# A change to a kernel

A Trainium2 kernel in raw Bass. Each change is traced through the code before it is run; then its result is given, and at the end why.

## The inputs

From the reference program:

~~~python
D_MODEL = 1024
BATCH = 1
SEQ = 256
DEPTH = 2
HEAD_DIM = 64
GDN_WIDTH = 3 * D_MODEL // 8
CONV_WIDTH = D_MODEL // 4
FOX_WIDTH = D_MODEL - GDN_WIDTH - CONV_WIDTH
MIX_WIDTH = GDN_WIDTH + CONV_WIDTH + FOX_WIDTH
GDN_HEADS = GDN_WIDTH // HEAD_DIM
FOX_HEADS = FOX_WIDTH // HEAD_DIM
GDN_SHORT_CONV = 4
GDN_CHUNK = 64
CONV_KERNEL = 31
FOX_BLOCK = 128
FFN_DENSE = ((8 * D_MODEL // 3 + 127) // 128) * 128
N_EXPERTS = 8
TOP_K = 2
FFN_EXPERT = 7 * D_MODEL // 2
MOE_BLOCK = 128
N_DENSE = (DEPTH + 1) // 2
N_MOE = DEPTH // 2
DEEPNORM_ALPHA = (2 * DEPTH) ** 0.25
DEEPNORM_BETA = (8 * DEPTH) ** -0.25
LN_EPS = 1e-5
NORM_EPS = 1e-6
IN_SIZES = (GDN_WIDTH, GDN_WIDTH, GDN_WIDTH, GDN_HEADS, GDN_HEADS, GDN_WIDTH,
            2 * CONV_WIDTH,
            FOX_WIDTH, FOX_WIDTH, FOX_WIDTH, FOX_HEADS)
IN_COLS = sum(IN_SIZES)
DEPTH_2 = 1
CHUNK = 64
Q_BLOCK = 128
A_HEADS = 8
A_HEAD_DIM = 64
A_WIDTH = A_HEADS * A_HEAD_DIM
IDX_HEADS = 4
IDX_DIM = 64
TOPK_MAX = 256
def setup_inputs(seed=0):
    out = dict(first_inputs(seed))
    for name, value in second_inputs(seed + 1).items():
        if name != "x":
            out[name + "_2"] = value
    return out
def setup_inputs(seed=0):
    import zlib
    import numpy as np
    out = dict(_drawn_inputs(seed))
    spreads = {}
    factors = {'gdn_norm_w': 3.026,
     'cnv_dw_b': 3.656,
     'cnv_ln_g': 3.473,
     'cnv_ln_b': 7.7,
     'ffn1_norm_2': 4.639,
     'mix_norm_2': 3.427,
     'a_q_gain_2': 8.0,
     'a_k_gain_2': 8.0,
     'ssm_lambda_re_2': 64.0,
     'ssm_lambda_im_2': 27.8,
     'ssm_log_dt_2': 30.232,
     'ssm_b_re_2': 39.816,
     'ssm_b_im_2': 40.448,
     'ssm_c_re_2': 40.36,
     'ssm_c_im_2': 39.4,
     'mem_norm_2': 8.0,
     'm_q_gain_2': 8.0,
     'm_k_gain_2': 8.0,
     'ffn2_norm_2': 7.118,
     'final_norm_2': 7.762,
     'rel_bias_2': 4.414}
    for name, (base, spread) in spreads.items():
        noise = np.random.default_rng([zlib.crc32(name.encode()), seed]).standard_normal(out[name].shape)
        drawn = base * np.exp(spread * noise) if base else spread * noise
        out[name] = jnp.asarray(drawn.astype(out[name].dtype))
    for name, factor in factors.items():
        out[name] = (out[name] * factor).astype(out[name].dtype)
    return out
~~~

## The kernel

This version passes the check below. Parts that the changes do not touch are left out, as marked.

~~~python
from contextlib import ExitStack
import numpy as np
import concourse.bass as bass
from concourse import mybir
F32 = mybir.dt.float32
F32R = mybir.dt.float32r
I32 = mybir.dt.int32
ALU = mybir.AluOpType
ACT = mybir.ActivationFunctionType
AX_X = mybir.AxisListType.X
P = 128
D = 1024
T = 256
TT = T // P
DT = D // P
DEPTH = 2
ALPHA = float((2 * DEPTH) ** 0.25)
LN_EPS, NORM_EPS = 1e-5, 1e-6
HD = 64
GW, CW, XW = 384, 256, 384
H = GW // HD
HP = H // 2
TAPS = 31
CHUNK = 64
FFN = 2816
E, FE = 8, 3584
CAP = P
FC = 256
RING = 6
# ... lines 30 to 39 left out
FFN_CHUNKS, MOE_CHUNKS = FFN // FC, FE // FC
# ... lines 41 to 44 left out
AH, IH, MH = 8, 4, 4
TOPK = 64
NS = 8
# ... lines 48 to 59 left out
R2_LDT, R2_FFN1, R2_MIX, R2_MEM, R2_FFN2, R2_LRE, R2_LIM, R2_D, ROWS2 = 0, 8, 16, 24, 32, 40, 48, 56, 58
TWO_PI = (6.28125, 0.0019350051879882812, 3.0199157663446e-07)
ROUND = 12582912.0
PI_F = 3.1415925
ARENA = 27672
R_GCONV, R_DW, R_DWB, R_MIX, ROWS1 = 0, 36, 98, 100, 108
# ... lines 66 to 70 left out
def shape_constants():
# ... lines 72 to 96 left out
    return {k: np.ascontiguousarray(v, dtype=np.float32) for k, v in t.items()}
def constant_offsets():
    at, out = 0, {}
    for k, v in shape_constants().items():
        out[k] = (at, v.shape[1])
# ... lines 102 to 109 stand in the diff
def stage(name):
    return [names.index(name) for names in ONCE if name in names][0] + 1
class Steps:
    def __init__(self, eng, sem):
        self.eng, self.sem, self.n = eng, sem, 0
    def do(self, ins):
        self.n += 1
        ins.then_inc(self.sem, 1)
    def settle(self):
        self.eng.wait_ge(self.sem, self.n)
class Ring:
# ... lines 121 to 123 left out
        self.before = None
    def slot(self, n):
        return self.data[:, (n + self.shift) % RING, :]
    def load(self, sp, n, dst, src, more=0):
        if n + 1 > RING or not isinstance(more, int):
            sp.wait_ge(self.used, n + 1 - RING + more)
# ... lines 130 to 136 left out
        for d, r in parts:
            sp.dma_start(d, r).then_inc(self.loaded[n % RING], 16)
    def halves(self, n):
        return 32 * (n // RING + 1)
    def arrived(self, eng, n, rounds=0):
        eng.wait_ge(self.loaded[n % RING], self.halves(n) + 32 * rounds)
class Gated:
    def __init__(self, sem, kind, ring, hi, lo, first, split_before, chunks, chunks_before, up_banks, y_banks, x, bufs):
        self.ring, self.hi, self.lo, self.n0, self.m0 = ring, hi, lo, first, split_before
# ... lines 146 to 162 left out
def two_block_kernel(nc, a, out):
    CO, CONST_W = constant_offsets()
    with ExitStack() as ctx:
# ... lines 166 to 179 left out
        def sem(name):
            if name not in S:
                S[name] = ctx.enter_context(nc.semaphore(name))
            return S[name]
        bank = [ctx.enter_context(nc.psum_tensor(f"bank{i}", [P, 512], F32)) for i in range(8)]
# ... lines 185 to 192 left out
        consts = sb("consts_sb", [P, CONST_W])
        def const(name, k=0, w=None):
            o, width = CO[name]
            w = w or width
            return consts[:, o + k * w:o + (k + 1) * w]
        ident, ones, half = const("ident"), const("ones"), const("half")
        ring_data = sb("ring_data", [P, RING, 8 * FC])
        ring = Ring(ring_data, [sem(f"loaded{i}") for i in range(RING)], sem("weights_used"), sem("weights_hi"), sem("weights_lo"))
        x = sb("x", [P, TT, D])
        actT = sb("actT", [P, DT, T])
        lnp = sb("lnp", [P, 2, D])
        prow = sb("prow", [P, DEPTH, P])
        pcol = sb("pcol", [P, DEPTH, P])
        hpar = sb("hpar", [P, DEPTH, 24])
        nrmw = sb("nrmw", [P, DEPTH, HD])
        cln = sb("cln", [P, DEPTH, 2, CW])
        router_sb = sb("router_sb", [P, DT, E])
        headg = sb("headg", [P, 4, HD])
# ... lines 211 to 272 left out
        yacc = ar(TT, D)
# ... lines 274 to 279 left out
        Ysb = ar(D)
        Pm, PG, PGT = ar(TT, CAP), ar(TT, CAP), ar(TT, P)
# ... lines 282 to 284 left out
        sm = Small()
# ... lines 286 to 288 left out
        bst, mv, std, rstd = sm(TT, 2, 6), sm(TT, 2), sm(TT), sm(TT)
# ... lines 290 to 294 left out
        prow2, pcol2 = prow[:, 0, :], pcol.rearrange("p a b -> p (a b)")
# ... lines 296 to 321 left out
        relb, relb_bc = over(AH), over(AH, P)
        braw, blk = over(2, NS, 16), over(2, NS, 32)
        craw, cd = over(2, 2, HD), over(2, 2, 2, HD)
        btmp = over(2, NS, 16)
# ... lines 326 to 331 left out
        bufs2 = ffn_buffers(2, at_bu + 3 * 8 * FC, cln.rearrange("p a b c -> p (a b c)").rearrange("p (s j c) -> p s j c", s=2, j=TT))
        final_g = qa.rearrange("p j c -> p (j c)")
        xT2_lo = split_parts("xT_lo2", "lnp", 0, DT, T)
        sm = Small(sm.at)
# ... lines 336 to 342 stand in the diff
            v = ap.unsqueeze(axis)
            shape = list(v.shape)
            shape[axis] = n
            return v.broadcast_to(shape)
# ... lines 347 to 364 left out
        ffn = Gated(sem, "ffn", ring, hi1, lo_slots, MIX_LOADS, 0, FFN_CHUNKS, 0, *dense_banks, (xT_hi, xT1_lo), bufs1)
        ffn1 = Gated(sem, "ffn", ring2, hi2, lo_slots, N_FFN1, 0, FFN_CHUNKS, FFN_CHUNKS, *dense_banks, (xT_hi, xT2_lo), bufs2)
        ffn2 = Gated(sem, "ffn", ring2, hi2, lo_slots, N_FFN2, FFN_LOADS, FFN_CHUNKS, 2 * FFN_CHUNKS, *dense_banks, (xT_hi, xT2_lo), bufs2)
        experts = Gated(sem, "moe", ring, hi1, lo_slots, n_moe, FFN_LOADS, MOE_CHUNKS, 0, [[4], [5]], [[6, 7]], (xg_hi, xg_lo), bufs1)
# ... lines 369 to 374 left out
        def _(sp):
            sp.dma_start(x[:, :, :], a["x"][0].rearrange("(j p) d -> p j d", p=P)).then_inc(sem("x_loaded"), 16)
            def mixer(l):
                n0 = (MIX_LOADS + FFN_LOADS) * l
                for m, (c, w, _) in enumerate(PROJ):
                    ring.load(sp, n0 + m, ring.slot(n0 + m)[:, 0:8 * w].rearrange("p (k c) -> p k c", k=DT), cols(a["w_in"][l], c, w))
                for m in range(OUT_LOADS):
                    n = n0 + len(PROJ) + m
                    ring.load(sp, n, ring.slot(n).rearrange("p (k c) -> p k c", k=DT), cols(a["w_out"][l], FC * m, FC))
            def up(f, w1, w3, c, at, r):
                for half in range(2):
                    n = f.n0 + at + half
                    f.ring.load(sp, n, f.ring.slot(n).rearrange("p (k c) -> p k c", k=4),
# ... lines 388 to 391 left out
            def first(f, w1, w3, w2, r=0):
                up(f, w1, w3, 0, 0, r)
# ... lines 394 to 422 left out
            sp.wait_ge(sem("npass_ready"), 1)
# ... lines 424 to 429 left out
            ring2.before = lambda n: sp.wait_ge(ring.used, npass * (E * MOE_LOADS) + (n_moe + n + 1 - RING))
# ... lines 431 to 448 left out
            sp.wait_ge(sem("x_done"), 1)
            sp.dma_start(out[0].rearrange("(j p) d -> p j d", p=P), x[:, :, :]).then_inc(sem("out_stored"), 16)
            sp.wait_ge(sem("out_stored"), 16)
# ... lines 452 to 472 stand in the diff
                    pool.wait_ge(sem("ln_done"), u)
                pool.dma_start(lnp[:, 0, :], a[g][u // 2].partition_broadcast(P)).then_inc(sem("lnp_loaded"), 16)
                pool.dma_start(lnp[:, 1, :], a[b][u // 2].partition_broadcast(P)).then_inc(sem("lnp_loaded"), 16)
            def mixer(l):
                pool.wait_ge(sem("logs_ready"), l + 1)
                for j in range(TT):
                    nc.gpsimd.tensor_tensor(four(GM[:, j]), bc(bc(const("gt64"), 1, HP), 1, 2), bc4(gs[:, j, 0:H], P), ALU.mult).then_inc(sem("masked_logs"), 1)
                    nc.gpsimd.tensor_tensor(four(GU[:, j]), bc(bc(const("le64"), 1, HP), 1, 2), bc4(gs[:, j, 0:H], P), ALU.mult).then_inc(sem("masked_logs"), 1)
                for j in range(TT):
                    nc.gpsimd.tensor_tensor(GF[:, j], bc(const("gt256", j, T), 1, H), bc(gs[:, j, H:2 * H], 2, T), ALU.mult).then_inc(sem("masked_forget"), 1)
# ... lines 483 to 485 left out
                for j in range(TT):
                    pool.wait_ge(sem("gdn_act"), 12 * l + 5 + 2 * (j + 1))
                    nc.gpsimd.tensor_tensor(DTm[:, j], DTm[:, j], bc(const("le64"), 1, H), ALU.mult).then_inc(sem("decay_causal"), 1)
                for n in range(LEVELS):
                    for j in range(TT):
# ... lines 491 to 496 left out
                        nc.gpsimd.tensor_tensor(Cl[n % 2][:, j], Lm[:, j], bc(const("lvl", n, P), 1, H), ALU.mult).then_inc(sem("coupling"), 1)
            for l in range(DEPTH):
# ... lines 499 to 504 stand in the diff
                pool.dma_start(prow2[r:r + n, :], a[k][0].rearrange("(t p) -> t p", p=P)).then_inc(ld, 16)
            for r, k in ((R2_LRE, "ssm_lambda_re_2"), (R2_LIM, "ssm_lambda_im_2")):
                pool.dma_start(prow2[r:r + NS, :], a[k][0].rearrange("(j q) p -> j (q p)", q=2)).then_inc(ld, 16)
            pool.dma_start(log_dt[0:NS, :], a["ssm_log_dt_2"][0].rearrange("(j q) -> j q", q=2)).then_inc(sem("dt_loaded"), 16)
            for i, k in enumerate(("a_q_gain_2", "a_k_gain_2", "m_q_gain_2", "m_k_gain_2")):
                pool.dma_start(headg[:, i, :], a[k][0].partition_broadcast(P)).then_inc(ld, 16)
            for i, k in enumerate(("ssm_b_re_2", "ssm_b_im_2")):
                pool.dma_start(braw[:, i], a[k][0].rearrange("(j q) p c -> (q p) j c", q=2)).then_inc(ld, 16)
            for i, k in enumerate(("ssm_c_re_2", "ssm_c_im_2")):
                pool.dma_start(craw[:, i], a[k][0].rearrange("(u g) c p -> (g c) u p", u=2)).then_inc(ld, 16)
# ... lines 515 to 522 stand in the diff
            while n < T:
                c_, s_ = bc(cn, 2, n), bc(sn, 2, n)
                st.settle()
                for dst, x0, x1, op in ((Ct, Ct, St, ALU.subtract), (St, St, Ct, ALU.add)):
                    y0, y1 = (t_[:, 0:NS * n].rearrange("p (j n) -> p j n", j=NS) for t_ in pw)
# ... lines 528 to 532 left out
                st.do(nc.gpsimd.tensor_tensor(t0, cn, sn, ALU.mult))
                st.do(nc.gpsimd.tensor_tensor(t1, sn, sn, ALU.mult))
                st.do(nc.gpsimd.tensor_tensor(q26[4], cn, cn, ALU.mult))
                st.settle()
                st.do(nc.gpsimd.tensor_tensor(cn, q26[4], t1, ALU.subtract))
# ... lines 538 to 544 stand in the diff
                pool.wait_ge(sem("toep_act"), h + 1)
                pool.dma_start(toep[h], tstage[:, h, :]).then_inc(sem("toep_stored"), 16)
            pool.wait_ge(sem("toep_stored"), 16 * AH)
            flat = toep.rearrange("h p c -> (h p c)")
            for j, (o, w) in enumerate(((0, P), (P, T))):
                first = 255 - P * j
# ... lines 551 to 553 left out
            pool.wait_ge(sem("dve_stage"), stage("keys_chosen"))
# ... lines 555 to 557 left out
            pool.dma_start(final_g, a["final_norm_2"][0].partition_broadcast(P)).then_inc(sem("final_gain"), 16)
        @block.tensor
        def _(pe):
# ... lines 561 to 572 left out
                    pe.wait_ge(sem("xT_act"), 2 * plain(u))
                    pe.wait_ge(sem("xT_dve"), 2 * plain(u))
            def mixer(l):
                n0 = (MIX_LOADS + FFN_LOADS) * l
# ... lines 577 to 589 stand in the diff
                        if m - 4 == GLUA_LOAD:
# ... lines 591 to 593 left out
                    wt = ring.slot(n0 + m)[:, 0:8 * w].rearrange("p (k c) -> p k c", k=DT)
# ... lines 595 to 599 left out
                    else:
                        for t in range(w // P):
# ... lines 602 to 607 stand in the diff
                    for q, lhs in enumerate((const("le64"), const("gt64"), const("inhalf", 0, P), const("inhalf", 1, P))):
# ... lines 609 to 611 left out
                for m in range(8):
# ... lines 613 to 616 left out
                    mm(bk(4 + (m + 1) % 4, 384), const("gt64") if tr else const("le64"), src, start=True, stop=True).then_inc(sem("gdn_psum"), 1)
# ... lines 618 to 739 left out
                transpose_x(3 * l + 2, x, (sem("ln_done"), 2 * l + 1))
# ... lines 741 to 760 left out
            def down(f, c, r=0):
# ... lines 762 to 765 left out
                for q in range(2):
                    for j in range(f.tiles):
                        t = slice(P * j, P * j + P)
                        for d in range(2):
                            cd = slice(512 * d, 512 * d + 512)
# ... lines 771 to 791 left out
            def moe():
# ... lines 793 to 812 left out
                def scatter(it):
                    pe.wait_ge(sem("ysb_ready"), it * 2 + 2)
                    pe.wait_ge(sem("pgT_ready"), it + 1)
                    pe.wait_ge(sem("moe_zeroed"), it + 1)
                    for j in range(TT):
                        for q in range(2):
                            mm(bank[2 * j + q][:, :], PGT[:, j, :], Ysb[:, 512 * q:512 * q + 512], start=True, stop=True).then_inc(sem("scatter_psum"), 1)
# ... lines 820 to 840 left out
            def prepare():
                pe.wait_ge(sem("params2_loaded"), 16 * 16)
# ... lines 843 to 849 stand in the diff
                    mm(bank[5 + h % 2][:, :], relb_bc[0:32, h, :], const("hot")[0:32, :], start=True, stop=True).then_inc(sem("toep_psum"), 1)
                transpose_x(T_MEM, memx, (sem("rms_done"), 2))
                actT_arrived(T_MEM)
                pe.wait_ge(sem("pcol_ready"), 2)
                for m in range(2):
                    ring2.arrived(pe, N_MEM + m)
                    wt = ring2.slot(N_MEM + m).rearrange("p (k c) -> p k c", k=DT)
                    for j in range(TT):
                        for k in range(DT):
# ... lines 859 to 865 stand in the diff
                        i = nc.tensor.transpose(bk(6, 2, 2, P)[:, g, r], cd[:, r, g].rearrange("p q c -> p (q c)"), ident)
                i.then_inc(sem("pe_stage"), 1)
                pe.wait_ge(sem("dve_stage"), stage("mk_normed"))
# ... lines 869 to 917 left out
                pe.wait_ge(sem("dve_stage"), stage("heads_normed"))
# ... lines 919 to 928 left out
                pe.wait_ge(sem("dve_stage"), stage("states_ready"))
# ... lines 930 to 1002 left out
                pe.wait_ge(sem("act_stage"), stage("ys_ready"))
# ... lines 1004 to 1020 left out
            transpose_x(3, x, (sem("ln_done"), 2))
# ... lines 1022 to 1031 left out
            pe.wait_ge(sem("act_stage"), stage("mkT_act"))
# ... lines 1033 to 1037 left out
        def _(act):
            def a_(o, i, f, inc, **kw):
                nc.scalar.activation(o, i, f, **kw).then_inc(sem(inc), 1)
# ... lines 1041 to 1089 left out
            def norm_std(u):
                act.wait_ge(sem("ln_var"), u + 1)
                a_(std[:, 0:TT], mv[:, :, 1], ACT.Sqrt, "ln_std", bias=LN_EPS)
            def mixer(l):
# ... lines 1094 to 1101 stand in the diff
                    b = m % 4
                    if kind == "tokA":
# ... lines 1104 to 1112 left out
                    elif kind == "fqk":
                        t = (c - C_FQ) // P
                        nq = min(max(3 - t, 0), 2)
                        if nq:
                            a_(fqk[:, t:t + nq, :], bk(b, 2, T)[:, 0:nq], ACT.Copy, "proj_act" if nq == 2 else "act_steps", scale=HD ** -0.5)
                        if nq < 2:
# ... lines 1119 to 1124 stand in the diff
                a_(lg1[:, :, :], lg1[:, :, :], ACT.Ln, "act_gate", bias=1.0)
                a_(beta[:, :, :], tokA[:, :, 6:12], ACT.Sigmoid, "act_gate")
# ... lines 1127 to 1181 left out
            def moe():
# ... lines 1183 to 1192 left out
                def expert(it, is_last):
# ... lines 1194 to 1205 left out
                    act.wait_ge(ring.used, r * 6 + n_moe + MOE_LOADS)
# ... lines 1207 to 1213 left out
            def rms(u, src, ready):
# ... lines 1215 to 1217 left out
                act.wait_ge(sem("rms_sq"), TT * (u + 1))
                a_(r2[:, :], ss2[:, :], ACT.Sqrt, "rms_std", scale=1.0 / D, bias=NORM_EPS)
# ... lines 1220 to 1229 stand in the diff
                    a_(tstage[:, h, :], bank[5 + h % 2][:, :], ACT.Copy, "toep_act")
                act.wait_ge(sem("mem_loaded"), 16)
# ... lines 1232 to 1236 left out
                act.wait_ge(sem("dve_stage"), stage("mk_sumsq"))
                a_(rq[:, 0:TT * MH], ssq[:, 0:TT * MH], ACT.Sqrt, "act_stage", scale=1.0 / HD, bias=NORM_EPS)
                act.wait_ge(sem("pe_stage"), stage("mkT_psum"))
                a_(mkT[:, :, :], bk(4, 2, T), ACT.Copy, "act_stage")
            def branches():
                def project(m):
                    c, w, kind = PROJ2[m]
                    act.wait_ge(ring2.used, N_PROJ2 + m + 1)
# ... lines 1245 to 1251 stand in the diff
                        a_(kiT, bank[b][:, 0:T], ACT.Copy, "act_steps")
                        a_(wi[:, :, :], bank[b][:, T:T + TT * IH].rearrange("p (j h) -> p j h", j=TT), ACT.Copy, "proj2_act", scale=IH ** -0.5)
# ... lines 1254 to 1273 left out
                act.wait_ge(sem("dve_stage"), stage("heads_sumsq"))
# ... lines 1275 to 1305 left out
                act.wait_ge(ring2.used, N_GLU + 1)
                for j in range(TT):
# ... lines 1308 to 1316 stand in the diff
            xT_out(3)
            mixer(1)
# ... lines 1319 to 1327 stand in the diff
            xT_out(T_MIX, gain(R2_MIX))
            branches()
            rms(3, x, (sem("x_mixed"), 1))
            first(ffn2)
# ... lines 1332 to 1335 left out
        def _(dve):
            v = nc.vector
            st = Steps(dve, sem("dve_steps"))
            def xT_out(u, scale=None, actT=actT):
                for b in (1, 3):
# ... lines 1341 to 1343 left out
                    else:
                        st.do(v.tensor_scalar(actT[:, 2 * b, :], bk(b, 2, T)[:, 0], scale(2 * b), None, ALU.mult))
                        v.tensor_scalar(actT[:, 2 * b + 1, :], bk(b, 2, T)[:, 1], scale(2 * b + 1), None, ALU.mult).then_inc(sem("xT_dve"), 1)
# ... lines 1347 to 1389 left out
            def dense(f, u):
# ... lines 1391 to 1399 left out
                dve.wait_ge(f.ring.used, f.n0 + FFN_LOADS)
            def layer_norm(u):
# ... lines 1402 to 1405 left out
                for j in range(TT):
                    i = v.bn_aggr(mv[:, j, :], bst[:, j].rearrange("p a b -> p (a b)"))
                    if j == 0:
                        st.do(i)
                i.then_inc(sem("ln_var"), 1)
# ... lines 1411 to 1425 stand in the diff
                dve.wait_ge(sem("ln_done"), u + 1)
            def mixer(l):
                n0 = (MIX_LOADS + FFN_LOADS) * l
                if l == 0:
# ... lines 1430 to 1432 left out
                    dve.wait_ge(sem("pcol_psum"), 1)
                    v.tensor_copy(pcol[:, :, 0:ROWS1], bk(4, 2, P)[:, :, 0:ROWS1]).then_inc(sem("pcol_ready"), 1)
                    dve.wait_ge(sem("exp_a"), 1)
# ... lines 1436 to 1438 left out
                    dve.wait_ge(sem("pcol_ready"), 1)
# ... lines 1440 to 1454 left out
                for t in range(9):
                    ld = 3 + t // 2
# ... lines 1457 to 1512 left out
                for n in range(LEVELS):
                    for g in range(4):
                        j, hb = g // 2, g % 2
                        hs = slice(3 * hb, 3 * hb + 3)
# ... lines 1517 to 1610 left out
            def moe():
# ... lines 1612 to 1638 left out
                dve.wait_ge(sem("pe_stage"), stage("place_psum"))
# ... lines 1640 to 1645 left out
                st.do(v.tensor_scalar(cnt[:, 2:3], cnt[:, 1:2], float(E), -1.0, ALU.mult, ALU.add))
                st.do(v.tensor_scalar(posx[:, :, 1, :], posx[:, :, 0, :], -1.0 - CAP, None, ALU.add))
# ... lines 1648 to 1659 stand in the diff
                def choose(it):
                    v.tensor_copy(poscol[:, :], posx.rearrange("p j a e -> p j (a e)")[:, :, bass.ds(it, 1)].rearrange("p j o -> p (j o)")).then_inc(sem("pos_ready"), 1)
                    dve.wait_ge(sem("pos_ready"), it + 1)
                    v.tensor_scalar(Pm[:, 0, :], const("iota"), poscol[:, 0:1], None, ALU.is_equal)
                    v.tensor_scalar(Pm[:, 1, :], const("iota"), poscol[:, 1:2], None, ALU.is_equal).then_inc(sem("perm_ready"), 1)
# ... lines 1665 to 1680 left out
                def expert(it, is_last):
# ... lines 1682 to 1696 left out
                    dve.wait_ge(ring.used, r * 6 + n_moe + MOE_LOADS)
                    v.tensor_copy(Ysb[:, 512:1024], bank[7][:, :]).then_inc(sem("ysb_ready"), 1)
                    dve.wait_ge(sem("ysb_ready"), it * 2 + 4)
                    v.memset(bank[6][:, :], 0.0)
# ... lines 1701 to 1706 stand in the diff
                add(last + 1)
# ... lines 1708 to 1733 left out
            def op(ins):
# ... lines 1735 to 1792 stand in the diff
                op(v.tensor_copy(bT[:, :, :, :], bk(5, 2, 2, P)))
# ... lines 1794 to 1797 left out
                v.tensor_reduce(ssq[:, 0:TT * MH].rearrange("p (j h) -> p j h", j=TT), hbuf[:, :, 0:T].rearrange("p j (h d) -> p j h d", d=HD), AX_X, ALU.add).then_inc(sem("dve_stage"), 1)
                dve.wait_ge(sem("act_stage"), stage("mk_std"))
# ... lines 1800 to 1806 left out
                i.then_inc(sem("dve_stage"), 1)
            def branches():
# ... lines 1809 to 1814 left out
                v.tensor_reduce(ssq.rearrange("p (j h) -> p j h", j=TT), hbuf[:, :, 0:832].rearrange("p j (h d) -> p j h d", d=HD), AX_X, ALU.add).then_inc(sem("dve_stage"), 1)
                dve.wait_ge(sem("act_stage"), stage("heads_std"))
# ... lines 1817 to 1829 left out
                i.then_inc(sem("dve_stage"), 1)
                dve.wait_ge(sem("dve_stage"), stage("heads_normed"))
                dve.wait_ge(sem("idx_rel"), IH)
# ... lines 1833 to 1845 left out
                for _ in range(TOPK // 8):
                    for j, c in enumerate(parts):
                        st.do(v.max(max8[:, j, :], work[:, c]))
                    st.settle()
                    for j, c in enumerate(parts):
                        st.do(v.match_replace(out=work[:, c], in_to_replace=max8[:, j, :], in_values=work[:, c], imm_value=-3.0e38))
# ... lines 1852 to 1858 stand in the diff
                        t0, t1, t2 = hbuf[:, 0, 0:T], hbuf[:, 0, T:2 * T], hbuf[:, 0, 2 * T:3 * T]
# ... lines 1860 to 1874 left out
                v.tensor_copy(r2[:, :], r2[:, :]).then_inc(sem("dve_stage"), 1)
                dve.wait_ge(sem("pe_stage"), stage("y_psum"))
                for t in range(2):
                    v.scalar_tensor_tensor(uT[:, t, :], uT[:, t, :], pcol2[:, R2_D + t:R2_D + t + 1], bank[t][:, 0:T], ALU.mult, ALU.add).then_inc(sem("y_read"), 1)
# ... lines 1879 to 1937 left out
            def first(f):
                for at in range(2):
                    low(f, at)
            def fed(f, u):
                dense(f, u)
                for j in range(TT):
                    for q in range(2):
                        xs = x[:, j, 512 * q:512 * q + 512]
                        i = v.scalar_tensor_tensor(xs, bank[2 * j + q][:, :], 0.5, xs, ALU.mult, ALU.add)
                        if 2 * j + q < 3:
# ... lines 1948 to 1955 stand in the diff
            rms(2, x, hbuf)
# ... lines 1957 to 1965 left out
            v.tensor_tensor(x[:, :, :], hbuf[:, :, :], bc(final_g, 1, TT), ALU.mult).then_inc(sem("x_done"), 1)
# ... lines 1967 to 1985 left out
~~~

## The check

Each version is built for the chip and then run in the instruction-level simulator with its race detector on. The run must end, and the outputs must be finite and agree with the reference within bounds. A version can fail by a data race, a semaphore race, a deadlock, NaN or inf, wrong values, a read of memory that it has not written, or a refusal by the build. The simulator fills memory that was never written with NaN and refuses most reads of bytes that still belong to an earlier tile.

## Change 1, to the kernel above

~~~diff
--- before.py
+++ after.py
@@ -102,8 +102,8 @@
         at += v.shape[1]
     return out, at
 ONCE = (
-    ("relb_ready", "angle_reduced", "angles_ready", "blocks_ready", "mk_sumsq", "mk_normed", "heads_sumsq", "heads_normed",
-     "keys_chosen", "states_ready"),
+    ("lambda_inverse", "mk_sumsq", "mk_normed", "heads_sumsq", "heads_normed", "keys_chosen", "states_ready"),
+    ("relb_ready", "angle_reduced", "blocks_ready", "powers_ready"),
     ("dt_ready", "unit_act", "mk_std", "mkT_act", "heads_std", "ys_ready"),
     ("router_psum", "place_psum", "bc_psum", "mkT_psum", "y_psum"),
 )
@@ -336,7 +336,7 @@
         ss2, r2 = sm(TT), sm(TT)
         ssq, rq = sm(TT * 13), sm(TT * 13)
         q26 = [sm(NS) for _ in range(16)]
-        wi, log_dt = sm(TT, IH), sm(2)
+        wi, log_dt, lam2 = sm(TT, IH), sm(2), sm(2, NS)
         max8 = sm(2, 8)
         aneg, asum, arec = sm(AH + MH, TT), sm(AH + MH, TT), sm(AH + MH, TT)
         def bc(ap, axis, n):
@@ -452,21 +452,7 @@
         @block.gpsimd
         def _(pool):
             st = Steps(pool, sem("pool_steps"))
-            ld = sem("params_loaded")
-            pool.dma_start(consts[:, :], a["consts"]).then_inc(sem("consts_loaded"), 16)
-            for l in range(DEPTH):
-                pool.dma_start(prow[R_GCONV:R_GCONV + 36, l, :], a["gdn_conv_w"][l].rearrange("k (t p) -> (k t) p", p=P)).then_inc(ld, 16)
-                pool.dma_start(prow[R_DW:R_DW + 2 * TAPS, l, :], a["cnv_dw_w"][l].rearrange("k (t p) -> (k t) p", p=P)).then_inc(ld, 16)
-                pool.dma_start(prow[R_DWB:R_DWB + 2, l, :], a["cnv_dw_b"][l].rearrange("(t p) -> t p", p=P)).then_inc(ld, 16)
-                pool.dma_start(prow[R_MIX:R_MIX + 8, l, :], a["mix_scale"][l].rearrange("(t p) -> t p", p=P)).then_inc(ld, 16)
-                pool.dma_start(hpar[:, l, 0:6], a["gdn_dt_bias"][l].partition_broadcast(P)).then_inc(ld, 16)
-                pool.dma_start(hpar[:, l, 6:12], a["fox_f_bias"][l].partition_broadcast(P)).then_inc(ld, 16)
-                pool.dma_start(hpar[:, l, 12:18], a["gdn_a_log"][l].partition_broadcast(P)).then_inc(ld, 16)
-                pool.dma_start(nrmw[:, l, :], a["gdn_norm_w"][l].partition_broadcast(P)).then_inc(ld, 16)
-                pool.dma_start(cln[:, l, 0, :], a["cnv_ln_g"][l].partition_broadcast(P)).then_inc(ld, 16)
-                pool.dma_start(cln[:, l, 1, :], a["cnv_ln_b"][l].partition_broadcast(P)).then_inc(ld, 16)
-            pool.dma_start(router_sb[:, :, :], a["moe_router"][0].rearrange("(k p) e -> p k e", p=P)).then_inc(ld, 16)
-            pool.wait_ge(sem("consts_loaded"), 16)
+            pool.wait_ge(sem("consts_loaded"), 32)
             def layer_norm_params(u):
                 g, b = [("ln_mix_g", "ln_mix_b"), ("ln_ffn_g", "ln_ffn_b")][u % 2]
                 if u:
@@ -499,6 +485,55 @@
                 layer_norm_params(2 * l)
                 mixer(l)
                 layer_norm_params(2 * l + 1)
+            def op(ins):
+                st.do(ins)
+                st.settle()
+            def states_parameters():
+                g, tt = nc.gpsimd, nc.gpsimd.tensor_tensor
+                pool.wait_ge(sem("params2_loaded"), 16 * 16)
+                g.tensor_copy(relb_bc[0:32], bc(relb[0:32, :], 2, P)).then_inc(sem("pool_stage"), 1)
+                st.do(g.tensor_scalar(headg[:, 0:3:2, :], headg[:, 0:3:2, :], HD ** -0.5, None, ALU.mult))
+                st.do(g.memset(blk[:, :, :, :], 0.0))
+                lr, li = pcol2[:, R2_LRE:R2_LRE + NS], pcol2[:, R2_LIM:R2_LIM + NS]
+                cn, sn = q26[0], q26[1]
+                pool.wait_ge(sem("pcol_ready"), 2)
+                pool.wait_ge(sem("act_stage"), stage("dt_ready"))
+                st.do(tt(q26[6], lr, q26[5], ALU.mult))
+                op(tt(q26[7], li, q26[5], ALU.mult))
+                op(g.tensor_scalar(q26[9], q26[7], float(1 / (2 * np.pi)), ROUND, ALU.mult, ALU.add))
+                op(g.tensor_scalar(q26[9], q26[9], ROUND, None, ALU.subtract))
+                for part in TWO_PI:
+                    op(g.tensor_scalar(q26[10], q26[9], -part, None, ALU.mult))
+                    op(tt(q26[7], q26[7], q26[10], ALU.add))
+                g.tensor_scalar(q26[10], q26[7], PI_F, -PI_F, ALU.min, ALU.max).then_inc(sem("pool_stage"), 1)
+                pool.wait_ge(sem("act_stage"), stage("unit_act"))
+                op(tt(q26[12], q26[11], q26[11], ALU.mult))
+                op(g.tensor_scalar(cn, q26[12], -2.0, 1.0, ALU.mult, ALU.add))
+                st.do(tt(q26[13], q26[8], cn, ALU.mult))
+                st.do(tt(q26[14], q26[8], sn, ALU.mult))
+                op(g.tensor_scalar(q26[13], q26[13], 1.0, None, ALU.subtract))
+                st.do(tt(q26[5], q26[13], lr, ALU.mult))
+                st.do(tt(q26[6], q26[14], li, ALU.mult))
+                st.do(tt(q26[7], q26[14], lr, ALU.mult))
+                op(tt(q26[9], q26[13], li, ALU.mult))
+                st.do(tt(q26[5], q26[5], q26[6], ALU.add))
+                op(tt(q26[7], q26[7], q26[9], ALU.subtract))
+                pool.wait_ge(sem("dve_stage"), stage("lambda_inverse"))
+                st.do(tt(q26[5], q26[5], q26[15], ALU.mult))
+                op(tt(q26[7], q26[7], q26[15], ALU.mult))
+                fr, fi = bc(q26[5], 2, 16), bc(q26[7], 2, 16)
+                for r, (b0, b1, o) in enumerate(((0, 1, ALU.subtract), (1, 0, ALU.add))):
+                    st.do(tt(btmp[:, 0], fr, braw[:, b0], ALU.mult))
+                    op(tt(btmp[:, 1], fi, braw[:, b1], ALU.mult))
+                    for q in range(2):
+                        hs = slice(HD * q, HD * q + HD)
+                        op(tt(blk[hs, r, :, 16 * q:16 * q + 16], btmp[hs, 0], btmp[hs, 1], o))
+                for r in range(2):
+                    for q in range(2):
+                        i = g.tensor_scalar(cd[:, r, :, q, :], craw[:, r], const("parity")[:, q:q + 1], (1.0, -1.0)[r], ALU.mult, ALU.mult)
+                        if (r, q) != (1, 1):
+                            st.do(i)
+                i.then_inc(sem("pool_stage"), 1)
             pool.wait_ge(sem("ln_done"), 3)
             ld = sem("params2_loaded")
             for r, k, n in ((R2_FFN1, "ffn1_norm_2", 8), (R2_MIX, "mix_norm_2", 8), (R2_MEM, "mem_norm_2", 8), (R2_FFN2, "ffn2_norm_2", 8), (R2_D, "ssm_d_2", 2)):
@@ -515,8 +550,9 @@
             pool.dma_start(relb[0:32, :], a["rel_bias_2"]).then_inc(ld, 16)
             pool.wait_ge(sem("dt_loaded"), 16)
             nc.gpsimd.tensor_copy(prow2[R2_LDT:R2_LDT + NS, :].rearrange("j (q p) -> j q p", q=2), bc(log_dt[0:NS, :], 2, HD)).then_inc(sem("dt_spread"), 1)
+            states_parameters()
             cn, sn, t0, t1 = q26[0], q26[1], q26[2], q26[3]
-            pool.wait_ge(sem("dve_stage"), stage("angles_ready"))
+            pool.wait_ge(sem("ln_done"), 4)
             st.do(nc.gpsimd.memset(Ct[:, :, 0:1], 1.0))
             st.do(nc.gpsimd.memset(St[:, :, 0:1], 0.0))
             n = 1
@@ -538,7 +574,7 @@
                 st.do(nc.gpsimd.tensor_tensor(sn, t0, t0, ALU.add))
                 n *= 2
             st.settle()
-            nc.gpsimd.memset(q26[2][:, :], 0.0).then_inc(sem("powers_ready"), 1)
+            nc.gpsimd.memset(q26[2][:, :], 0.0).then_inc(sem("pool_stage"), 1)
             pool.wait_ge(sem("x_fed"), 1)
             pool.dma_start(memx[:, :, :], a["mem_2"][0].rearrange("(j p) d -> p j d", p=P)).then_inc(sem("mem_loaded"), 16)
             for h in range(AH):
@@ -577,13 +613,7 @@
                 if l == 0:
                     pe.wait_ge(sem("consts_loaded"), 16)
                     transpose_x(0, x, (sem("x_loaded"), 16))
-                    pe.wait_ge(sem("params_loaded"), 16 * (10 * DEPTH + 1))
-                    for k in range(DEPTH):
-                        i = nc.tensor.transpose(bank[4][:, P * k:P * k + ROWS1], prow[0:ROWS1, k, :], ident[0:ROWS1, 0:ROWS1])
-                    i.then_inc(sem("pcol_psum"), 1)
                 actT_arrived(3 * l)
-                if l == 0:
-                    pe.wait_ge(sem("pcol_ready"), 1)
                 for m, (c, w, kind) in enumerate(PROJ):
                     ring.arrived(pe, n0 + m)
                     if m >= 4:
@@ -602,6 +632,12 @@
                             for k in range(DT):
                                 i = mm(bk(b, 2, T)[:, t], wt[:, k, P * t:P * t + P], actT[:, k, :], start=k == 0, stop=k == DT - 1)
                     i.then_inc(ring.used, 1)
+                    if l == 0 and m == 1:
+                        pe.wait_ge(sem("consts_loaded"), 32)
+                        pe.wait_ge(sem("params_loaded"), 16 * (10 * DEPTH + 1))
+                        for k in range(DEPTH):
+                            i = nc.tensor.transpose(bank[4][:, P * k:P * k + ROWS1], prow[0:ROWS1, k, :], ident[0:ROWS1, 0:ROWS1])
+                        i.then_inc(sem("pcol_psum"), 1)
                 pe.wait_ge(sem("logs_ready"), l + 1)
                 for j in range(TT):
                     g = gs[:, j, 0:H]
@@ -843,7 +879,7 @@
                 pe.wait_ge(sem("dt_spread"), 1)
                 nc.tensor.transpose(bank[4][:, 0:ROWS2], prow2[0:ROWS2, :], ident[0:ROWS2, 0:ROWS2]).then_inc(sem("pcol_psum"), 1)
             def prepare_more():
-                pe.wait_ge(sem("dve_stage"), stage("relb_ready"))
+                pe.wait_ge(sem("pool_stage"), stage("relb_ready"))
                 for h in range(AH):
                     if h >= 2:
                         pe.wait_ge(sem("toep_act"), h - 1)
@@ -859,7 +895,7 @@
                             i = mm(bk((4, 7)[m], TT, FC)[:, j], memT[:, k, P * j:P * j + P], wt[:, k, :], start=k == 0, stop=k == DT - 1)
                     i.then_inc(ring2.used, 1)
                 pe.wait_ge(sem("toep_act"), AH)
-                pe.wait_ge(sem("dve_stage"), stage("blocks_ready"))
+                pe.wait_ge(sem("pool_stage"), stage("blocks_ready"))
                 for g in range(2):
                     for r in range(2):
                         nc.tensor.transpose(bk(5, 2, 2, P)[:, g, r], blk[:, r, 4 * g:4 * g + 4, :].rearrange("p j c -> p (j c)"), ident)
@@ -1094,8 +1130,6 @@
                 n0 = (MIX_LOADS + FFN_LOADS) * l
                 if l == 0:
                     xT_out(0)
-                    act.wait_ge(sem("params_loaded"), 16 * (10 * DEPTH + 1))
-                    a_(hpar[:, :, 18:24], hpar[:, :, 12:18], ACT.Exp, "exp_a")
                 def project(m):
                     c, w, kind = PROJ[m]
                     act.wait_ge(ring.used, n0 + m + 1)
@@ -1119,6 +1153,9 @@
                             a_(fqk[:, t + nq:t + 2, :], bk(b, 2, T)[:, nq:2], ACT.Copy, "proj_act")
                 for m in range(3):
                     project(m)
+                if l == 0:
+                    act.wait_ge(sem("params_loaded"), 16 * (10 * DEPTH + 1))
+                    a_(hpar[:, :, 18:24], hpar[:, :, 12:18], ACT.Exp, "exp_a")
                 act.wait_ge(sem("gates_abs"), l + 1)
                 a_(lg1[:, :, :], az[:, :, :], ACT.Exp, "act_gate", scale=-1.0)
                 act.wait_ge(sem("act_gate"), 3 * l + 1)
@@ -1220,10 +1257,6 @@
             def prepare():
                 act.wait_ge(sem("pcol_ready"), 2)
                 a_(q26[5][:, :], pcol2[:, R2_LDT:R2_LDT + NS], ACT.Exp, "act_stage")
-                act.wait_ge(sem("dve_stage"), stage("angle_reduced"))
-                a_(q26[8][:, :], q26[6][:, :], ACT.Exp, "act_steps")
-                a_(q26[1][:, :], q26[10][:, :], ACT.Sin, "act_steps")
-                a_(q26[11][:, :], q26[10][:, :], ACT.Sin, "act_stage", scale=0.5)
             def prepare_more():
                 for h in range(AH):
                     act.wait_ge(sem("toep_psum"), h + 1)
@@ -1245,7 +1278,7 @@
                     b = m % 4
                     o = bk(b, TT, w)
                     if m == 0:
-                        act.wait_ge(sem("powers_ready"), 1)
+                        act.wait_ge(sem("pool_stage"), stage("powers_ready"))
                     if kind == "qi":
                         a_(qiT[:, :, :], o, ACT.Copy, "proj2_act")
                     elif kind == "kiw":
@@ -1308,9 +1341,29 @@
                     for q in range(2):
                         a_(gl[:, j, 512 * q:512 * q + 512], bank[2 * j + q][:, :], ACT.Sigmoid, "glu_sig")
                 xT_out(T_MERGED)
+            def unit_factors():
+                act.wait_ge(sem("pool_stage"), stage("angle_reduced"))
+                a_(q26[8][:, :], q26[6][:, :], ACT.Exp, "act_steps")
+                a_(q26[1][:, :], q26[10][:, :], ACT.Sin, "act_steps")
+                a_(q26[11][:, :], q26[10][:, :], ACT.Sin, "act_stage", scale=0.5)
             def first(f):
                 for at in range(2):
                     high(f, at)
+            act.dma_start(consts[:, 0:P], a["consts"][:, 0:P]).then_inc(sem("consts_loaded"), 16)
+            act.dma_start(consts[:, P:], a["consts"][:, P:]).then_inc(sem("consts_loaded"), 16)
+            ld = sem("params_loaded")
+            for l in range(DEPTH):
+                act.dma_start(prow[R_GCONV:R_GCONV + 36, l, :], a["gdn_conv_w"][l].rearrange("k (t p) -> (k t) p", p=P)).then_inc(ld, 16)
+                act.dma_start(prow[R_DW:R_DW + 2 * TAPS, l, :], a["cnv_dw_w"][l].rearrange("k (t p) -> (k t) p", p=P)).then_inc(ld, 16)
+                act.dma_start(prow[R_DWB:R_DWB + 2, l, :], a["cnv_dw_b"][l].rearrange("(t p) -> t p", p=P)).then_inc(ld, 16)
+                act.dma_start(prow[R_MIX:R_MIX + 8, l, :], a["mix_scale"][l].rearrange("(t p) -> t p", p=P)).then_inc(ld, 16)
+                act.dma_start(hpar[:, l, 0:6], a["gdn_dt_bias"][l].partition_broadcast(P)).then_inc(ld, 16)
+                act.dma_start(hpar[:, l, 6:12], a["fox_f_bias"][l].partition_broadcast(P)).then_inc(ld, 16)
+                act.dma_start(hpar[:, l, 12:18], a["gdn_a_log"][l].partition_broadcast(P)).then_inc(ld, 16)
+                act.dma_start(nrmw[:, l, :], a["gdn_norm_w"][l].partition_broadcast(P)).then_inc(ld, 16)
+                act.dma_start(cln[:, l, 0, :], a["cnv_ln_g"][l].partition_broadcast(P)).then_inc(ld, 16)
+                act.dma_start(cln[:, l, 1, :], a["cnv_ln_b"][l].partition_broadcast(P)).then_inc(ld, 16)
+            act.dma_start(router_sb[:, :, :], a["moe_router"][0].rearrange("(k p) e -> p k e", p=P)).then_inc(ld, 16)
             mixer(0)
             dense(ffn)
             norm_std(1)
@@ -1319,9 +1372,10 @@
             moe()
             norm_std(3)
             prepare()
+            first(ffn1)
             rms(0, x, (sem("ln_done"), 4))
-            first(ffn1)
             split_xT(T_FFN1, gain(R2_FFN1))
+            unit_factors()
             dense(ffn1)
             prepare_more()
             rms(2, x, (sem("x_fed"), 1))
@@ -1411,15 +1465,12 @@
                 dve.wait_ge(sem("ln_std"), u + 1)
                 st.do(v.reciprocal(rstd[:, 0:TT], std[:, 0:TT]))
                 st.settle()
-                for j in range(TT):
-                    st.do(v.tensor_scalar(x[:, j, :], x[:, j, :], mv[:, j, 0:1], rstd[:, j:j + 1], ALU.subtract, ALU.mult))
                 dve.wait_ge(sem("lnp_loaded"), 32 * (u + 1))
-                st.settle()
-                for j in range(TT):
-                    st.do(v.tensor_tensor(x[:, j, :], x[:, j, :], lnp[:, 0, :], ALU.mult))
-                st.settle()
-                for j in range(TT):
-                    i = v.tensor_tensor(x[:, j, :], x[:, j, :], lnp[:, 1, :], ALU.add)
+                for j in range(TT):
+                    st.do(v.scalar_tensor_tensor(x[:, j, :], x[:, j, :], mv[:, j, 0:1], lnp[:, 0, :], ALU.subtract, ALU.mult))
+                st.settle()
+                for j in range(TT):
+                    i = v.scalar_tensor_tensor(x[:, j, :], x[:, j, :], rstd[:, j:j + 1], lnp[:, 1, :], ALU.mult, ALU.add)
                     if j == 0:
                         st.do(i)
                 i.then_inc(sem("ln_done"), 1)
@@ -1648,12 +1699,6 @@
                 st.settle()
                 v.tensor_copy(npass_i[:, :], cnt[:, 1:3]).then_inc(sem("npass_ready"), 1)
                 st.do(v.tensor_scalar(posx[:, :, 0, :], posx[:, :, 0, :], -1.0, None, ALU.add))
-                st.do(v.tensor_scalar(yacc[:, :, :], x[:, :, :], ALPHA, None, ALU.mult))
-                v.memset(PGT[:, :, :], 0.0).then_inc(sem("pgT_ready"), 1)
-                v.memset(Ysb[:, 0:512], 0.0).then_inc(sem("ysb_ready"), 1)
-                v.memset(Ysb[:, 512:], 0.0).then_inc(sem("ysb_ready"), 1)
-                v.memset(bank[6][:, :], 0.0)
-                v.memset(bank[7][:, :], 0.0).then_inc(sem("moe_zeroed"), 1)
                 dve.wait_ge(sem("npass_ready"), 1)
                 st.settle()
                 last = dve.value_load(npass_i[0:1, 1:2], min_val=E - 1, max_val=2 * E - 1)
@@ -1701,6 +1746,13 @@
                     v.memset(bank[7][:, :], 0.0).then_inc(sem("moe_zeroed"), 1)
                 choose(0)
                 gathered(0)
+                st.do(v.tensor_scalar(yacc[:, :, :], x[:, :, :], ALPHA, None, ALU.mult))
+                v.memset(PGT[:, :, :], 0.0).then_inc(sem("pgT_ready"), 1)
+                v.memset(Ysb[:, 0:512], 0.0).then_inc(sem("ysb_ready"), 1)
+                v.memset(Ysb[:, 512:], 0.0).then_inc(sem("ysb_ready"), 1)
+                v.memset(bank[6][:, :], 0.0)
+                v.memset(bank[7][:, :], 0.0).then_inc(sem("moe_zeroed"), 1)
+                st.settle()
                 with dve.Fori(0, last) as it:
                     expert(it, False)
                 expert(last, True)
@@ -1735,58 +1787,17 @@
                 st.do(ins)
                 st.settle()
             def prepare():
-                tt = v.tensor_tensor
                 dve.wait_ge(sem("pcol_psum"), 2)
                 v.tensor_copy(pcol2[:, 0:ROWS2], bank[4][:, 0:ROWS2]).then_inc(sem("pcol_ready"), 1)
-                v.tensor_copy(relb_bc[0:32], bc(relb[0:32, :], 2, P)).then_inc(sem("dve_stage"), 1)
-                dve.wait_ge(sem("dve_stage"), stage("relb_ready"))
+            def lambda_inverse():
                 lr, li = pcol2[:, R2_LRE:R2_LRE + NS], pcol2[:, R2_LIM:R2_LIM + NS]
-                cn, sn = q26[0], q26[1]
-                dve.wait_ge(sem("act_stage"), stage("dt_ready"))
-                op(tt(q26[6], lr, q26[5], ALU.mult))
-                op(tt(q26[7], li, q26[5], ALU.mult))
-                op(v.tensor_scalar(q26[9], q26[7], float(1 / (2 * np.pi)), ROUND, ALU.mult, ALU.add))
-                op(v.tensor_scalar(q26[9], q26[9], ROUND, None, ALU.subtract))
-                op(v.scalar_tensor_tensor(q26[10], q26[9], -TWO_PI[0], q26[7], ALU.mult, ALU.add))
-                op(v.scalar_tensor_tensor(q26[10], q26[9], -TWO_PI[1], q26[10], ALU.mult, ALU.add))
-                op(v.scalar_tensor_tensor(q26[10], q26[9], -TWO_PI[2], q26[10], ALU.mult, ALU.add))
-                v.tensor_scalar(q26[10], q26[10], PI_F, -PI_F, ALU.min, ALU.max).then_inc(sem("dve_stage"), 1)
-                op(v.tensor_scalar(headg[:, 0:3:2, :], headg[:, 0:3:2, :], HD ** -0.5, None, ALU.mult))
-                dve.wait_ge(sem("act_stage"), stage("unit_act"))
-                op(tt(q26[12], q26[11], q26[11], ALU.mult))
-                op(v.tensor_scalar(cn, q26[12], -2.0, 1.0, ALU.mult, ALU.add))
-                op(tt(q26[13], q26[8], cn, ALU.mult))
-                v.tensor_tensor(q26[14], q26[8], sn, ALU.mult).then_inc(sem("dve_stage"), 1)
-                dve.wait_ge(sem("dve_stage"), stage("angles_ready"))
-                op(tt(q26[15], lr, lr, ALU.mult))
-                op(tt(q26[5], li, li, ALU.mult))
-                op(tt(q26[15], q26[15], q26[5], ALU.add))
-                op(v.reciprocal(q26[15], q26[15]))
-                op(v.tensor_scalar(q26[13], q26[13], 1.0, None, ALU.subtract))
-                op(tt(q26[5], q26[13], lr, ALU.mult))
-                op(tt(q26[6], q26[14], li, ALU.mult))
-                op(tt(q26[5], q26[5], q26[6], ALU.add))
-                op(tt(q26[5], q26[5], q26[15], ALU.mult))
-                op(tt(q26[7], q26[14], lr, ALU.mult))
-                op(tt(q26[9], q26[13], li, ALU.mult))
-                op(tt(q26[7], q26[7], q26[9], ALU.subtract))
-                op(tt(q26[7], q26[7], q26[15], ALU.mult))
-                fr, fi = bc(q26[5], 2, 16), bc(q26[7], 2, 16)
-                op(v.memset(blk[:, :, :, :], 0.0))
-                for r, (b0, b1, o) in enumerate(((0, 1, ALU.subtract), (1, 0, ALU.add))):
-                    op(tt(btmp[:, 0], fr, braw[:, b0], ALU.mult))
-                    op(tt(btmp[:, 1], fi, braw[:, b1], ALU.mult))
-                    for q in range(2):
-                        hs = slice(HD * q, HD * q + HD)
-                        op(tt(blk[hs, r, :, 16 * q:16 * q + 16], btmp[hs, 0], btmp[hs, 1], o))
-                for r in range(2):
-                    for q in range(2):
-                        i = v.tensor_scalar(cd[:, r, :, q, :], craw[:, r], const("parity")[:, q:q + 1], (1.0, -1.0)[r], ALU.mult, ALU.mult)
-                        if (r, q) != (1, 1):
-                            st.do(i)
-                i.then_inc(sem("dve_stage"), 1)
+                st.do(v.tensor_tensor(lam2[:, 0, :], lr, lr, ALU.mult))
+                op(v.tensor_tensor(lam2[:, 1, :], li, li, ALU.mult))
+                op(v.tensor_tensor(lam2[:, 0, :], lam2[:, 0, :], lam2[:, 1, :], ALU.add))
+                v.reciprocal(q26[15][:, :], lam2[:, 0, :]).then_inc(sem("dve_stage"), 1)
             def prepare_more():
                 tt = v.tensor_tensor
+                dve.wait_ge(sem("pool_stage"), stage("blocks_ready"))
                 rms(1, memx, memx)
                 xT_out(T_MEM, gain(R2_MEM), memT)
                 dve.wait_ge(sem("pe_stage"), stage("bc_psum"))
@@ -1852,7 +1863,7 @@
                     st.settle()
                 v.tensor_scalar(score, work, -2.5e38, NEG, ALU.is_gt, ALU.mult).then_inc(sem("dve_stage"), 1)
                 dve.wait_ge(sem("bu_act"), NS)
-                dve.wait_ge(sem("powers_ready"), 1)
+                dve.wait_ge(sem("pool_stage"), stage("powers_ready"))
                 for sign in (-1, 1):
                     for j in range(NS):
                         c, s, br, bi = Ct[:, j, :], St[:, j, :], bu[:, j, 0, :], bu[:, j, 1, :]
@@ -1948,8 +1959,10 @@
                             st.do(i)
                 i.then_inc(sem("x_fed"), 1)
             prepare()
+            dve.wait_ge(sem("pcol_ready"), 2)
+            lambda_inverse()
+            first(ffn1)
             rms(0, x, hbuf)
-            first(ffn1)
             split_xT(T_FFN1, xT2_lo, gain(R2_FFN1))
             fed(ffn1, 1)
             prepare_more()
~~~

### Trace

1. Hunks in diff order.
 - `ONCE`: `dve_stage` now starts with `lambda_inverse`; a `pool_stage` list is added.
 - `lam2`: 16 new fp32 per partition.
 - gpsimd head: constant and parameter DMAs leave; `wait_ge(consts_loaded, 32)`.
 - `states_parameters()` added on gpsimd: `relb_bc`, `headg`, `blk`, `q26`, `btmp`, `cd`.
 - Powers: wait on `ln_done` 4, last memset increments `pool_stage`.
 - PE: `pcol` transposes into bank 4 move after projection m = 1, with a wait for `consts_loaded` 32.
 - PE `prepare_more`: waits on `pool_stage`.
 - ACT: Exp of `hpar` moves after three projections; `unit_factors` moves out of `prepare`; constants go out as two DMAs, parameters follow; `first(ffn1)` precedes `rms`.
 - DVE: `layer_norm` fused; MoE zeroing moves after `gathered(0)`; `prepare` shrinks; `lambda_inverse` added.

2. Stage numbers. `dve_stage`: `lambda_inverse` 1, `mk_sumsq` 2 and so on; the reciprocal into `q26[15]` gives 1 before `prepare_more` gives 2. `pool_stage`: `relb_bc` copy 1, clamp of `q26[10]` 2, last `cd` 3, powers memset 4, which matches. `act_stage`: Exp of dt 1, Sin with scale 0.5 gives 2, `mk_std` 3. The counts agree.

3. Constants. Does a wait of 16 name one DMA? ACT issues `consts[:, 0:P]` with +16 on `consts_loaded`, and straight after it `consts[:, P:]` with +16 on the same semaphore, with no wait between. PE keeps `pe.wait_ge(sem("consts_loaded"), 16)` before `transpose_x(0, ...)`, which reads `ident`. The total is now 32. The Trainium skill's DMA page says a DMA's increments arrive as up to 16 separate engine completions, that completion is not FIFO per issuing engine, and that two DMAs in flight on one semaphore can satisfy a wait before the earlier has landed. Example: engines 0 to 7 finish both DMAs, 8 to 15 finish none; the value is 16 and half of `ident` is missing. The value 16 can be met by increments of either DMA. The old code had one DMA there. Other shared DMA semaphores in print are awaited at full count: `params_loaded` at 16 * 21, `lnp_loaded` at 32 * (u + 1), `toep_stored` at 16 * 8; the early consumer of `log_dt` has its own `dt_loaded`. This wait is ambiguous.

4. The 32 waits on PE and gpsimd are full counts and sound. The position of `ident` in the table lies in left-out lines.

5. PE `pcol` move. Does removing `pcol_ready` expose bank 4? Projections use banks 0 to 3 (`b = m % 4` on ACT). Bank 4 is next written after `logs_ready`, and ACT's gates wait for DVE's `gates_abs`, which follows the DVE copy out of bank 4. Deadlock? DVE waits `pcol_psum` 1; PE gives it after m = 1, needing only `actT` and the parameters. ACT runs projections 0, 1, 2, then Exp; m = 2 is issued after the transposes. No cycle is visible.

6. `layer_norm`. (x - mean) * g, settle, then * rstd + b: the same value as before. `rstd` is settled, and `lnp_loaded` is awaited before the first read of `lnp`. Closed.

7. MoE zeroing. `posx` is settled before `choose(0)`. PE's `scatter` still waits for `ysb_ready` 2, `pgT_ready` 1, `moe_zeroed` 1 on its first trip. `yacc` is settled before the `Fori`. The body of `gathered` is left out; printed lines show no conflict.

8. Overlay for `relb_bc` and `blk`, now written before `ln_done` 4. `over` is left out, but its allocation order is `relb`, `relb_bc`, then `braw`, `blk`, `craw`; the neighbours on both sides already receive DMAs after `ln_done` 3. `cd` and `btmp` are written after `pcol_ready` 2, which DVE gives after MoE. `Ct`, `St` wait for `ln_done` 4. No fault found.

9. `states_parameters` by hand. `op` issues, then settles. Order: `op(... q26[12])`, `op(... cn ...)`, `st.do(q13 = q8*cn)`, `st.do(q14 = q8*sn)`, `op(q13 = q13 - 1)`. Is the write of `q26[13]` settled before the subtract reads it? `op` settles only after its own instruction, so no wait stands between them. The rest of the function settles first: `q5`, `q6`, `q7`, `q9` are computed, the `op` on `q9` settles, then they are combined; `btmp` is settled before `blk`. The power loop too settles between `q26[4]` and its reader. The skill's GPSIMD page says completion does not hold back the next Pool instruction; its measured staleness is across cores, while this read is on the same partitions. An unguarded read-after-write remains by the kernel's own convention.

10. ACT and DVE reorder. Both do `first(ffn1)` before `rms(0)`. ACT's `unit_factors` waits for `pool_stage` 2, which needs `dt_ready` and `pcol_ready` 2, both given earlier. gpsimd waits for `unit_act` and `lambda_inverse`; DVE gives the latter before `first`. DVE's `blocks_ready` wait comes after `fed`. No cycle. `lam2` is written and settled before each use; `pcol2` is guarded by `pcol_ready` 2.

11. Gpsimd operands: all in SBUF, two-scalar `tensor_scalar`, `[P, 1]` parity pointer; none touches PSUM. `const("parity")` is loaded, given the wait of 32.

12. Weighing. Two places stand: the wait of 16 on a semaphore fed by two unordered DMAs, met at the very start on every run, and the unsettled `q26[13]`, met much later and less certain on one engine. The forecast is a failure as a semaphore race at `consts_loaded`. Passing would require the check to take same-queue DMAs as ordered and Pool as in order.

Verdict before the run: it fails with a semaphore race (chance of passing: 24 in 100).

### Result

The version failed with a semaphore race.

~~~text
SemaphoreRace: PE (I-1339) waits for semaphore $133 consts_loaded >= 16, which can be met by Activation (I-5965) (incremented it to 16) and also by Activation (I-5966) (incremented it to 32): on hardware the wait may pass after either.
~~~

## Trying a fix

Step 3 found it: the wait for 16 on `consts_loaded` by PE can be met by I-5965, the `consts[:, 0:P]` DMA, or I-5966, the `consts[:, P:]` DMA, both issued by Activation. Each needs its own semaphore. Step 9's unsettled `q26[13]` is mended too.

~~~diff
--- before.py
+++ after.py
@@ -453,5 +453,6 @@
         def _(pool):
             st = Steps(pool, sem("pool_steps"))
-            pool.wait_ge(sem("consts_loaded"), 32)
+            pool.wait_ge(sem("ident_loaded"), 16)
+            pool.wait_ge(sem("consts_loaded"), 16)
             def layer_norm_params(u):
                 g, b = [("ln_mix_g", "ln_mix_b"), ("ln_ffn_g", "ln_ffn_b")][u % 2]
@@ -511,5 +512,5 @@
                 op(g.tensor_scalar(cn, q26[12], -2.0, 1.0, ALU.mult, ALU.add))
                 st.do(tt(q26[13], q26[8], cn, ALU.mult))
-                st.do(tt(q26[14], q26[8], sn, ALU.mult))
+                op(tt(q26[14], q26[8], sn, ALU.mult))
                 op(g.tensor_scalar(q26[13], q26[13], 1.0, None, ALU.subtract))
                 st.do(tt(q26[5], q26[13], lr, ALU.mult))
@@ -612,5 +613,5 @@
                 n0 = (MIX_LOADS + FFN_LOADS) * l
                 if l == 0:
-                    pe.wait_ge(sem("consts_loaded"), 16)
+                    pe.wait_ge(sem("ident_loaded"), 16)
                     transpose_x(0, x, (sem("x_loaded"), 16))
                 actT_arrived(3 * l)
@@ -634,5 +635,5 @@
                     i.then_inc(ring.used, 1)
                     if l == 0 and m == 1:
-                        pe.wait_ge(sem("consts_loaded"), 32)
+                        pe.wait_ge(sem("consts_loaded"), 16)
                         pe.wait_ge(sem("params_loaded"), 16 * (10 * DEPTH + 1))
                         for k in range(DEPTH):
@@ -1350,5 +1351,5 @@
                 for at in range(2):
                     high(f, at)
-            act.dma_start(consts[:, 0:P], a["consts"][:, 0:P]).then_inc(sem("consts_loaded"), 16)
+            act.dma_start(consts[:, 0:P], a["consts"][:, 0:P]).then_inc(sem("ident_loaded"), 16)
             act.dma_start(consts[:, P:], a["consts"][:, P:]).then_inc(sem("consts_loaded"), 16)
             ld = sem("params_loaded")
~~~

Each semaphore now receives one DMA's 16, so every printed wait is a full count, and the table is still awaited whole by PE and gpsimd. The `op` on `q26[14]` settles `q26[13]` before its reader. One semaphore name is added while `powers_ready` is gone. Open risks are that `ident` must be the first P columns, and that the moved MoE zeroing or the early `relb_bc` and `blk` writes hide a conflict in left-out lines. Chance of passing: 75 in 100.

The patched version passed the check.

The run confirms a cure: each constant load has its own semaphore, and the waits on `ident_loaded` and `consts_loaded` count one transfer each; the patched version was not run on a chip. The split load stays. The `op` on `q26[14]` adds a wait before the subtract; no run tested that hunk alone, so its need is not proven. Separate semaphores were not the only cure: a wait for 32 before `transpose_x(0, ...)` would also be a full count, but it would hold the transposes until the whole table has landed. `powers_ready` stopped being a semaphore in change 1, where `pool_stage` took over its step; the patch itself only adds `ident_loaded`.

## Why change 1 failed

The deciding rule is in the Trainium skill's DMA page: two DMAs in flight on one semaphore can fill a count before the earlier has landed, and completion is not FIFO per issuing engine. Before the change one DMA carried the whole table, so a wait for 16 was its full count. Change 1 split it into two DMAs on `consts_loaded` and left PE's first wait at 16. The second DMA's increments are ordered neither after that wait nor after the first DMA's increments, so they can count toward the 16.

On a chip the same page says the wait can pass early, so PE could transpose with a partly landed `consts[:, 0:P]`, likely the identity (the offsets are left out); a chip was not run.

The trace in hindsight. The forecast was right. Step 3 decided it, with the right semaphore, wait and pair of DMAs. Step 5 says that PE needs only `actT` and the parameters to give `pcol_psum`; the code also waits for `ring.arrived` and for `consts_loaded` 32 there, which adds no visible cycle. Step 6's "same value as before" holds only up to rounding, since the order of the products changed.

Step 9's doubt is not settled by the result: the run stopped at `consts_loaded`. The patched version changes `st.do(tt(q26[14], q26[8], sn, ALU.mult))` to `op(...)`, which settles both `q26[13]` and `q26[14]` before the subtract, so it does not have that unguarded read.

Steps 4, 7 and 8 rested partly on left-out lines (constant offsets, `gathered`, `over`); the pass of the patched version supports them in the simulator only.

To carry over. When one DMA is split into two that increment the same semaphore, check every wait on it: a wait for the old count of 16 no longer identifies either transfer unless the second's increments are ordered after that wait or after the first's increments.
